# A change to a kernel

A Trainium2 kernel in Tile. Each change is traced through the code before it is run; then its result is given, and at the end why.

## The inputs

From the reference program:

~~~python
D_MODEL = 1024
BATCH = 1
SEQ = 256
DEPTH = 2
D_FF = 2816
EPS = 1e-6
Q_BLOCK = 128
NEG_INF = -1e30
MLA_HEADS = 8
MLA_NOPE_DIM = 64
MLA_ROPE_DIM = 32
MLA_V_DIM = 64
MLA_Q_RANK = 256
MLA_KV_RANK = 128
ROPE_BASE = 10000.0
DIFF_HEADS = 8
DIFF_HEAD_DIM = 32
POOL_WINDOWS = (2, 4, 8, 16)
POOL_GROUP = 128
POOL_WIDTH = POOL_GROUP * len(POOL_WINDOWS)
N_BRANCH = 3
BRANCH_WIDTH = 512
DIFF_QK = DIFF_HEADS * 2 * DIFF_HEAD_DIM
DIFF_V = DIFF_HEADS * 2 * DIFF_HEAD_DIM
GATE_WIDTH = N_BRANCH * D_MODEL
IN_SPLITS = (MLA_Q_RANK, MLA_KV_RANK, MLA_ROPE_DIM, DIFF_QK, DIFF_QK, DIFF_V, POOL_WIDTH, GATE_WIDTH)
IN_WIDTH = sum(IN_SPLITS)
HEAD_DIM = 64
D_PLE = 256
ATTN_Q_HEADS = 8
ATTN_KV_HEADS = 2
ATTN_GROUP = ATTN_Q_HEADS // ATTN_KV_HEADS
WINDOW = 128
ROPE_THETA = 500000.0
ROPE_DIM = HEAD_DIM // 4
MLSTM_HEADS = 4
MLSTM_CHUNK = 64
MLSTM_CONV = 4
GATE_CAP = 15.0
RWKV_HEADS = 4
RWKV_W_RANK = 64
RWKV_A_RANK = 64
RWKV_G_RANK = 128
RWKV_GN_EPS = 64e-5
def setup_inputs(seed=0):
    out = dict(first_inputs(seed))
    for name, value in second_inputs(seed + 1).items():
        if name != "x":
            out[name + "_2"] = value
    return out
def setup_inputs(seed=0):
    import zlib
    import numpy as np
    out = dict(_drawn_inputs(seed))
    spreads = {}
    factors = {'ffn1_norm': 2.886,
     'mla_q_norm': 8.0,
     'mla_kv_norm': 7.595,
     'diff_subln': 3.265,
     'pool_b': 3.71,
     'ffn2_norm': 3.968,
     'attn_sinks_2': 4.088,
     'mlstm_i_bias_2': 64.0,
     'rwkv_k_k_2': 34.408,
     'rwkv_ln_b_2': 8.0,
     'ln_ffn2_post_2': 3.016,
     'ln_ple_pre_2': 4.111}
    for name, (base, spread) in spreads.items():
        noise = np.random.default_rng([zlib.crc32(name.encode()), seed]).standard_normal(out[name].shape)
        drawn = base * np.exp(spread * noise) if base else spread * noise
        out[name] = __import__('jax').numpy.asarray(drawn.astype(out[name].dtype))
    for name, factor in factors.items():
        out[name] = (out[name] * factor).astype(out[name].dtype)
    return out
~~~

## The kernel

This version passes the check below. Parts that the changes do not touch are left out, as marked.

~~~python
import math
from contextlib import ExitStack, contextmanager
import numpy as np
import concourse.bass as bass
from concourse import mybir
F32 = mybir.dt.float32
F32R = mybir.dt.float32r
I32 = mybir.dt.int32
BF16 = mybir.dt.bfloat16
BF16_NP = mybir.dt.np(BF16)
AF = mybir.ActivationFunctionType
ALU = mybir.AluOpType
AX = mybir.AxisListType
PSUM = bass.MemoryType.PSUM
P = 128
T = 256
D = 1024
DFF = 2816
DEPTH = 2
CH = 2048
# ... lines 21 to 23 left out
EPS = 1e-6
# ... lines 25 to 58 left out
def layout(inp):
# ... lines 60 to 90 left out
    pair = [h for i in range(4) for h in (i, i + 4)]
    wq = w[:, :, :512].reshape(DEPTH, D, 8, 64)[:, :, pair].reshape(DEPTH, D, 512)
# ... lines 93 to 146 left out
    up = (p[None, :] > p[:, None]).astype(np.float32)
# ... lines 148 to 163 left out
    for q in range(P):
        if q % 64 < 8:
            rot[q + 8, q] = -1.0
        elif q % 64 < 16:
# ... lines 168 to 170 left out
    c["icnt"] = np.broadcast_to(np.concatenate([1.0 / np.minimum(t + 1, wd) for wd in (2, 4, 8, 16)]), (P, 64))
# ... lines 172 to 176 left out
    d["cst"] = np.ascontiguousarray(
        np.concatenate([np.asarray(c[n], np.float32) for n, _ in _const_names()], axis=1))
    d["msk"] = np.ascontiguousarray(
        np.concatenate([np.asarray(m[n]) for n, _ in _mask_names()], axis=1).astype(BF16_NP))
    return d
def two(b):
    return b.rearrange("p (a t) -> p a t", a=2)
def four(b):
    return b.rearrange("p (a t) -> p a t", a=4)
def bc(x, n):
    return x.unsqueeze(1).to_broadcast([x.shape[0], n, x.shape[1]])
class Net:
    def __init__(s, tc, ctx, A):
        s.tc, s.nc, s.A, s.n, s.tags = tc, tc.nc, A, 0, {}
# ... lines 191 to 198 stand in the diff
        s.moff, nm = _offsets(_mask_names())
        s.x = s.tile([P, 8, T], "x")
# ... lines 201 to 208 stand in the diff
        s.mhalf = s.tile([P, 16], "mhalf")
        nc.vector.memset(s.mhalf, -0.5)
    @contextmanager
    def phase(s, name, sb, ps):
        s.n += 1
        with s.tc.tile_pool(name=f"{name}_{s.n}", bufs=1, reuse_waits="tile") as a, \
                s.tc.tile_pool(name=f"{name}p_{s.n}", bufs=1, space=PSUM, reuse_waits="tile") as b:
            old = s.tags
            s.tags = {**old, **{t: (a, n) for t, n in sb.items()}, **{t: (b, n) for t, n in ps.items()}}
            yield
            s.tags = old
    def tile(s, shape, tag, dt=F32):
        s.n += 1
        pool, bufs = s.tags[tag]
        return pool.tile(shape, dt, tag=tag, name=f"{tag}_{s.n}", bufs=bufs)
    def t2(s, tag, dt=F32):
        return s.tile([P, 2, T], tag, dt)
    def ps(s, tag):
        return s.tile([P, 512], tag)
    def v(s, name, k=0, n=1):
        o, w = s.voff[name]
        return s.vec[:, o + k:o + k + n]
    def c(s, name, lo=0, hi=None):
        o, w = s.coff[name]
        return s.cst[:, o + lo:o + (w if hi is None else hi)]
# ... lines 234 to 280 stand in the diff
        s.nc.vector.tensor_scalar(v, ss, 1.0 / dim, eps, op0=ALU.mult, op1=ALU.add)
        s.nc.gpsimd.tensor_tensor(r, v, s.mhalf[:, :n], op=ALU.pow)
        return r, v
    def colsum(s, sq):
        b = s.ps("st")
        for h in range(2):
# ... lines 287 to 300 stand in the diff
        if gain is None:
            nc.scalar.activation(hi, src, AF.Copy)
            nc.vector.tensor_tensor(lo, src, hi.bitcast(F32), op=ALU.subtract)
# ... lines 304 to 309 stand in the diff
    def quad(w, i):
        if i not in w.ts:
            w.ts[i] = w.s.tile([P, min(4, w.n - 4 * i), T], w.tag, w.dt)
# ... lines 313 to 315 left out
    def pair(w, b):
        return w.quad(b // 2)[:, (b % 2) * 2:(b % 2) * 2 + 2]
class Act:
    def __init__(a, s, n, tag="act"):
        a.hi, a.lo = Wide(s, n, tag, F32R), Wide(s, n, tag, F32R)
    def __getitem__(a, k):
        return a.hi[k], a.lo[k]
class Norm:
    def __init__(n, s, gain):
        n.s, n.gain = s, gain
        n.act = Act(s, 8)
        n.acc = None
    def tile(n, k):
        if n.gain:
            n.s.split(*n.act[k], n.s.x[:, k], n.s.v(n.gain, k))
    def squares(n, b):
        s = n.s
        nc = s.nc
        sq = s.t2("sq")
        nc.scalar.activation(sq, s.x[:, 2 * b:2 * b + 2], AF.Square)
        if n.acc is not None:
            nc.vector.tensor_tensor(sq, n.acc, sq, op=ALU.add)
        n.acc = sq
    def step(n, b):
        n.tile(2 * b)
        n.tile(2 * b + 1)
        n.squares(b)
    def finish(n):
        s = n.s
        t = s.tile([P, T], "csum")
# ... lines 346 to 405 stand in the diff
        nc.vector.tensor_tensor(ga, two(g), bc(rb, 2), op=ALU.mult)
        nc.scalar.activation(ga, ga, AF.Silu)
        if j:
            u, = s.gemm([wu[j]], act, ("up",))
        nc.vector.tensor_tensor(ga, two(u), ga, op=ALU.mult)
        h = (s.t2("hh", F32R), s.t2("hl", F32R))
        s.split(h[0], h[1], ga)
        if prev is not None:
# ... lines 414 to 432 stand in the diff
    pi_ = s.tile([P, T], "row", I32)
    nc.scalar.dma_start(out=pi_, in_=pos_ap.to_broadcast([P, T]))
    ang, k, r = s.tile([P, T], "row"), s.tile([P, T], "row"), s.tile([P, T], "row")
# ... lines 436 to 441 left out
    c2 = float(np.float32(round((2 * math.pi - c1) * 2.0 ** 21) / 2.0 ** 21))
    c3 = float(np.float32(2 * math.pi - c1 - c2))
# ... lines 444 to 448 left out
    sin, cos = s.tile([P, T], "cs"), s.tile([P, T], "cs")
# ... lines 450 to 454 left out
def distances(s, pos_ap):
    nc = s.nc
    pk, pq = s.tile([P, T], "row", I32), s.tile([P, 2], "posq", I32)
    nc.scalar.dma_start(out=pk, in_=pos_ap.to_broadcast([P, T]))
    nc.scalar.dma_start(out=pq, in_=pos_ap.rearrange("o (h p) -> (o p) h", p=P))
    hk, lk = s.tile([P, T], "row"), s.tile([P, T], "row")
    hq, lq = s.tile([P, 2], "v2"), s.tile([P, 2], "r2")
    for src, hi, lo in ((pk, hk, lk), (pq, hq, lq)):
        sh = s.tile([P, T], "row", I32)[:, :src.shape[1]]
# ... lines 464 to 468 left out
    for h, o in ((1, slice(0, 256)), (0, slice(256, 384))):
        ks = slice(0, 256) if h else slice(0, 128)
        t = s.tile([P, T], "row")[:, ks]
# ... lines 472 to 476 left out
SMX = dict(mx=3, sm=3, rs=3)
# ... lines 478 to 485 left out
def transposed(s, blocks):
    nc = s.nc
    b = s.ps("PT")
    for i, a in enumerate(blocks):
        nc.tensor.transpose(b[:, i * P:(i + 1) * P], a, s.c("ident"))
    t = s.tile([P, len(blocks) * P], "pT")
    nc.scalar.activation(t, b[:, :len(blocks) * P], AF.Copy)
    return t
def mix_a(s, nrm, l, nxt):
    with s.phase("ma", dict(th=6, y=4, qk=4, cc=4, sc=3, pT=2, qm=2, lam=3, o8=2, **SMX),
                 dict(S=2, PT=2, O=1)):
        _mix_a(s, nrm, l, nxt)
# ... lines 498 to 510 stand in the diff
    cqa = (s.t2("pT", F32R), s.t2("pT", F32R))
    for k in range(2):
        s.split(cqa[0][:, k], cqa[1][:, k], cq[:, k], s.v(f"a_qn_{l}", k))
    cka = (s.tile([P, T], "row", F32R), s.tile([P, T], "row", F32R))
    s.split(cka[0], cka[1], ckv, s.v(f"a_kvn_{l}"))
    sq = s.t2("sc")
    nc.scalar.activation(sq, cq, AF.Square)
    sq1 = s.tile([P, T], "row")
    nc.vector.tensor_tensor(sq1, sq[:, 0], sq[:, 1], op=ALU.add)
    rq, _ = s.rstd(s.colsum(sq1), 2, 256)
    sq2 = s.tile([P, T], "row")
    nc.scalar.activation(sq2, ckv, AF.Square)
    rk, _ = s.rstd(s.colsum(sq2), 2, P)
    rqb, rkb = s.spread(rq, 96 ** -0.5), s.spread(rk)
    pin = s.tile([P, 4, T], "th")
    for j in range(2):
        b, = s.gemm([A["a_win"][l, 6 + j]], act)
        nc.vector.tensor_tensor(pin[:, 2 * j:2 * j + 2], two(b), r2, op=ALU.mult)
    wq, = s.weights([A["a_wuq"][l]], 2 * 768)
    qT, kT = Wide(s, 8, "qk"), Wide(s, 8, "qk")
    cos, sin = s.cs1
    for c in range(3):
        b = s.ps("S")
# ... lines 534 to 540 stand in the diff
                    nc.vector.tensor_tensor(qT[4 * c + 2 * j + e][:64], b[e * 64:e * 64 + 64, j * T:(j + 1) * T],
                                            rqb[e * 64:e * 64 + 64], op=ALU.mult)
        else:
            qr = s.t2("sc")
            nc.vector.tensor_tensor(qr, two(b), bc(rqb, 2), op=ALU.mult)
            br = s.ps("PT")
            nc.tensor.matmul(br, lhsT=s.c("rot"), rhs=qr.rearrange("p a t -> p (a t)"), start=True, stop=True)
            qs = s.t2("sc")
            nc.vector.tensor_tensor(qs, two(br), bc(sin, 2), op=ALU.mult)
            nc.vector.tensor_tensor(qr, qr, bc(cos, 2), op=ALU.mult)
            for h in range(8):
                e = slice(32 * (h % 4), 32 * (h % 4) + 32)
# ... lines 553 to 555 left out
    ks = s.tile([32, T], "row")
    nc.vector.tensor_tensor(ks, bkr[:32, :T], sin[:32], op=ALU.mult)
    nc.vector.tensor_tensor(kr, kr, cos[:32], op=ALU.mult)
# ... lines 559 to 570 stand in the diff
                                        rkb[e * 64:e * 64 + 64], op=ALU.mult)
# ... lines 572 to 578 stand in the diff
    aa = [s.tile([P, 4, T], "th"), s.tile([P, 4, T], "th")]
    pq = Act(s, 4, "th")
    cur = pin
    for st in range(4):
        sh = 1 << st
        dst = aa[st % 2]
        nc.vector.tensor_tensor(dst[:, st:, sh:], cur[:, st:, sh:], cur[:, st:, :T - sh], op=ALU.add)
        nc.vector.tensor_copy(dst[:, st:, :sh], cur[:, st:, :sh])
        m = s.tile([P, T], "row")
        nc.vector.scalar_tensor_tensor(m[:, 16:], dst[:, st, 16:], 0.5 / sh, pin[:, st, 16:], op0=ALU.mult, op1=ALU.subtract)
        nc.vector.tensor_tensor(m[:, :16], dst[:, st, :16], s.c("icnt", 16 * st, 16 * st + 16), op=ALU.mult)
        nc.vector.tensor_tensor(m[:, :16], m[:, :16], pin[:, st, :16], op=ALU.subtract)
        s.split(*pq[st], m)
        cur = dst
    for c in range(2):
# ... lines 594 to 600 stand in the diff
            nc.vector.tensor_scalar(y, b[:, j * T:(j + 1) * T], s.v(f"a_pb_{l}", g), s.v(f"a_ps_{l}", g),
                                    op0=ALU.add, op1=ALU.mult)
            s.split(*yp[g], y)
    dqk = Wide(s, 8, "cc")
    vd = []
    def proj(j):
        if j < 4:
            b, = s.gemm([A["a_win"][l, j]], act)
            nc.vector.scalar_tensor_tensor(dqk.pair(j), two(b), 32 ** -0.5 if j < 2 else 1.0, r2, op0=ALU.mult, op1=ALU.mult)
        else:
            if not vd:
                vd.append(s.tile([P, 2, 512], "cc"))
            b = s.gemm_t(A["a_win"][l, j], act)
            for h in range(2):
                nc.scalar.activation(vd[0][:, h, (j - 4) * T:(j - 3) * T], b[:, h * T:(h + 1) * T], AF.Copy,
                                     scale=nrm.r[:, h:h + 1])
    th = Wide(s, 24, "th")
    def gate(i):
        b, = s.gemm([A["a_win"][l, 8 + i]], act)
        g = th.pair(i)
        nc.vector.tensor_tensor(g, two(b), r2, op=ALU.mult)
        nc.scalar.activation(g, g, AF.Tanh, scale=0.5)
    def mla(qt):
        nk = P * (qt + 1)
        ob = s.ps("O")
        for pr in range(4):
# ... lines 627 to 636 left out
            pt = transposed(s, [sc[:, e, j * P:(j + 1) * P] for e in range(2) for j in range(qt + 1)])
# ... lines 638 to 650 left out
    lb = s.ps("st")
    nc.tensor.matmul(lb[:, :2], lhsT=s.c("ones")[:32], rhs=lp[:32], start=True, stop=True)
# ... lines 653 to 656 left out
    def diff(qt):
# ... lines 658 to 660 left out
        for j in range(4):
# ... lines 662 to 664 left out
            for e in range(2):
# ... lines 666 to 676 left out
                pt = transposed(s, [sc[:, 0, i * P:(i + 1) * P] for i in range(qt + 1)])
# ... lines 678 to 680 left out
                if hd == 7:
# ... lines 682 to 686 left out
                    r, _ = s.rstd(ss, 8, 64, tv="o8", tr="o8")
# ... lines 688 to 690 left out
                    for i in range(4):
                        nc.tensor.transpose(tb[:, i * P:(i + 1) * P], of[:, i * P:(i + 1) * P], s.c("ident"))
                    ts = slice(qt * P, (qt + 1) * P)
                    s.split(yd.hi.quad(0)[:, :, ts], yd.lo.quad(0)[:, :, ts], four(tb), nlam[:, 1:2])
# ... lines 695 to 704 left out
    for i in range(12):
        gate(i)
        for _ in range(2 if i % 2 == 0 else 1):
            next(it, None)
    for _ in it:
# ... lines 710 to 712 left out
    for n, y in ((2, yp), (0, ym), (1, yd)):
        for hf in range(2):
            w, = s.weights([A["a_wbr"][l, hf * 3 + n]])
# ... lines 716 to 722 stand in the diff
                if n == 2:
                    nc.vector.scalar_tensor_tensor(m, g, 1.0, two(bs[i]), op0=ALU.add, op1=ALU.mult)
                else:
                    t = s.t2("sc")
                    nc.vector.scalar_tensor_tensor(t, g, 1.0, two(bs[i]), op0=ALU.add, op1=ALU.mult)
                    nc.vector.tensor_tensor(m, m, t, op=ALU.add)
                if n == 1:
                    s.split(ma.hi.pair(2 * hf + i), ma.lo.pair(2 * hf + i), m, 0.5)
    def add(b, ps):
        xs = s.x[:, 2 * b:2 * b + 2]
        nc.vector.tensor_tensor(xs, xs, two(ps), op=ALU.add)
        nxt.step(b)
    b0, b1 = s.gemm([A["a_wout"][l, 0], A["a_wout"][l, 1]], ma)
    add(0, b0)
    add(1, b1)
    for j in (2, 3):
# ... lines 739 to 745 stand in the diff
    def shift(j, b):
        u, d = s.t2("ud"), s.t2("ud")
        nc.vector.tensor_tensor(u, two(b), r2, op=ALU.mult)
# ... lines 749 to 751 left out
            nc.vector.scalar_tensor_tensor(U[2 * j + i], d[:, i], s.v(f"b_mu_{l}", 2 * j + i), u[:, i], op0=ALU.mult, op1=ALU.add)
    half, omk, gam = s.tile([P, 4], "half"), s.tile([P, 2], "omk"), s.tile([P, 2, 4], "gam")
# ... lines 754 to 760 stand in the diff
    tw, sg = s.tile([P, T], "row"), s.tile([P, T], "sg")
    nc.scalar.activation(tw[:64], U[6][:64], AF.Tanh)
    nc.scalar.activation(tw[64:], U[6][64:], AF.Copy)
    nc.scalar.activation(sg, U[7], AF.Tanh, scale=0.5)
    nc.vector.tensor_scalar(sg, sg, 1.0, None, op0=ALU.add)
    yield
    bw, ba = s.ps("rw"), s.ps("rw")
# ... lines 768 to 770 left out
    lw, a = s.t2("el"), s.t2("el")
    for j in range(2):
        nc.scalar.activation(lw[:, j], bw[:, j * T:(j + 1) * T], AF.Tanh, bias=half[:, j:j + 1], scale=0.5)
        nc.scalar.activation(a[:, j], ba[:, j * T:(j + 1) * T], AF.Tanh, bias=half[:, 2 + j:3 + j], scale=0.5)
# ... lines 775 to 782 left out
    Ei, Ep = s.t2("el"), s.t2("el")
    nc.scalar.activation(Ei, L, AF.Exp, scale=-1.0)
    ep4, l4, e4 = (x.rearrange("p a (c t) -> p a c t", c=4) for x in (Ep, L, E))
    nc.vector.memset(ep4[:, :, :, 0:1], 1.0)
    for j in range(2):
        nc.scalar.activation(ep4[:, j, :, 1:], l4[:, j, :, :63], AF.Exp)
# ... lines 789 to 795 stand in the diff
        kc = s.v(f"b_kk_{l}", j)
        nc.scalar.activation(sq[:, j], U[2 + j], AF.Square, scale=kc)
        nc.vector.tensor_scalar(kk[:, j], U[2 + j], kc, None, op0=ALU.mult)
    bs = s.ps("st")
    for h in range(2):
        for j in range(2):
            nc.tensor.matmul(bs[:, (2 * h + j) * 2:(2 * h + j) * 2 + 2], lhsT=sq[:, j, h * P:(h + 1) * P], rhs=s.c("m2"),
                             start=True, stop=True)
    v8, rn = s.tile([P, 8], "t8"), s.tile([P, 8], "t8")
    nc.vector.tensor_scalar(v8, bs[:, :8], 1e-24, None, op0=ALU.max)
    nc.gpsimd.tensor_tensor(rn, v8, s.mhalf[:, :8], op=ALU.pow)
    yield
    bn = s.ps("rw")
    rx = s.tile([P, 8, 64], "ud")
    nc.vector.tensor_copy(rx, rn.unsqueeze(2).to_broadcast([P, 8, 64]))
    rxf = rx.rearrange("p a d -> p (a d)")
    for j in range(2):
        for h in range(2):
            q = (2 * h + j) * 2
            nc.tensor.matmul(bn[:, j * T + h * P:j * T + (h + 1) * P],
                             lhsT=rxf[:, q * 64:(q + 2) * 64], rhs=s.c("ident"), start=True, stop=True)
    k2 = s.t2("el")
# ... lines 818 to 820 left out
    nc.vector.tensor_tensor(kk, kk, two(bn), op=ALU.mult)
# ... lines 822 to 824 left out
    nc.vector.tensor_tensor(kk, kk, a, op=ALU.mult)
# ... lines 826 to 837 left out
    bb = s.ps("rw")
# ... lines 839 to 842 left out
    bg = s.ps("rw")
# ... lines 844 to 848 left out
        b = s.ps("rw")
        for h in range(2):
            for j in range(2):
                nc.tensor.transpose(b[:, (2 * h + j) * P:(2 * h + j + 1) * P], f(j, h), s.c("ident"))
# ... lines 853 to 857 left out
    for h in range(2):
        for j in range(2):
            for e in range(2):
                u = 4 * h + 2 * j + e
                b = s.ps("rw")
# ... lines 863 to 865 left out
                if u % 2 == 0:
                    un.append(s.tile([P, 2, 512], "ra"))
# ... lines 868 to 879 left out
        nc.vector.tensor_tensor(X[:, o], X[:, o], nb4(s.c("ident")), op=ALU.add)
        b = s.ps("rw")
        for i in range(4):
            nc.tensor.transpose(b[:, i * P:(i + 1) * P], X[:, 4 * h + i], s.c("ident"))
# ... lines 884 to 887 left out
    for st in range(5):
        for h in range(2):
            o = slice(4 * h, 4 * h + 4)
            b = s.ps("rw")
# ... lines 892 to 899 left out
                b = s.ps("rw")
# ... lines 901 to 904 left out
            b = s.ps("rw")
# ... lines 906 to 911 left out
    b = s.ps("rw")
# ... lines 913 to 917 left out
    b = s.ps("rw")
# ... lines 919 to 924 left out
    ub, yb = s.ps("rw"), s.ps("rw")
# ... lines 926 to 944 left out
            sb = s.ps("st")
# ... lines 946 to 969 left out
    yc, sq = s.tile([P, 8, 64], "el"), s.tile([P, 8, 64], "el")
    nc.vector.tensor_tensor(yc, y8, b8(mu), op=ALU.subtract)
    nc.scalar.activation(sq, yc, AF.Square)
    nc.vector.tensor_reduce(ss, sq, axis=AX.X, op=ALU.add)
    rg, _ = s.rstd(ss, 8, 64, 64e-5, "t8", "t8")
# ... lines 975 to 977 left out
    b = s.ps("rw")
    for h in range(2):
        for j in range(2):
            nc.tensor.transpose(b[:, (2 * j + h) * P:(2 * j + h + 1) * P], ycf[:, (2 * h + j) * P:(2 * h + j + 1) * P], s.c("ident"))
# ... lines 982 to 988 left out
def mlstm(s, nrm, l, rb, yh, yl):
    nc, A = s.nc, s.A
    act, r2 = nrm.act, bc(rb, 2)
    b, = s.gemm([A["b_win_if"][l]], act, width=64)
    gi, gf, one = (s.tile([4, T], "row") for _ in range(3))
# ... lines 994 to 1000 left out
    nc.scalar.activation(gf, gf, AF.Exp, scale=-15.0)
    nc.scalar.activation(gf, gf, AF.Ln, bias=1.0)
    nc.vector.memset(one, 1.0)
    G, M = s.tile([4, T], "row"), s.tile([4, T], "row")
# ... lines 1005 to 1013 left out
            nc.tensor.transpose(bt[:, (2 * i + h) * 4:(2 * i + h) * 4 + 4], x[:4, h * P:(h + 1) * P], s.c("ident")[:4, :4])
# ... lines 1015 to 1021 left out
        nc.vector.tensor_tensor(x, two(b), r2, op=ALU.mult)
# ... lines 1023 to 1030 left out
        nc.scalar.activation(t, o, AF.Tanh, scale=0.5)
# ... lines 1032 to 1039 left out
    for h in range(2):
        nc.scalar.activation(va[:, h, :, 0:64], b[:, h * T:(h + 1) * T].rearrange("p (a d) -> p a d", a=4), AF.Copy,
                             scale=nrm.r[:, h:h + 1])
# ... lines 1043 to 1045 left out
    nc.vector.tensor_tensor(so, two(bo), r2, op=ALU.mult)
    nc.scalar.activation(so, so, AF.Tanh, scale=0.5)
# ... lines 1048 to 1053 left out
        nc.tensor.matmul(bm[:, :T], lhsT=s.c("ident")[:4, hd:hd + 1].to_broadcast([4, P]), rhs=M[:4], start=True, stop=True)
# ... lines 1055 to 1084 left out
    rr, _ = s.rstd(ss, 8, 64, EPS, "t8", "t8")
    nc.vector.tensor_tensor(rr, rr, de, op=ALU.mult)
    h8 = s.tile([P, 8, 64], "sc")
    nc.vector.tensor_tensor(h8, num, rr.unsqueeze(2).to_broadcast([P, 8, 64]), op=ALU.mult)
# ... lines 1089 to 1093 left out
            nc.tensor.transpose(b[:, (2 * j + h) * P:(2 * j + h + 1) * P], nf[:, (2 * h + j) * P:(2 * h + j + 1) * P], s.c("ident"))
    nc.vector.scalar_tensor_tensor(so, so, 1.0, two(b), op0=ALU.add, op1=ALU.mult)
# ... lines 1096 to 1100 left out
def swa(s, nrm, l, rb, yh, yl):
    nc, A = s.nc, s.A
    act, r2 = nrm.act, bc(rb, 2)
# ... lines 1104 to 1111 left out
        nc.vector.tensor_tensor(x, x, bc(cos, n), op=ALU.mult)
# ... lines 1113 to 1115 left out
    nc.vector.tensor_tensor(kv, two(b), r2, op=ALU.mult)
    bv = s.ps("S")
    for h in range(2):
        nc.tensor.transpose(bv[:, h * P:(h + 1) * P], kv[:, 1, h * P:(h + 1) * P], s.c("ident"))
# ... lines 1120 to 1132 left out
    for qt in (1, 0):
        nk = P * (qt + 1)
        ob = s.ps("O")
        for i in range(4):
# ... lines 1137 to 1141 left out
            nc.vector.scalar_tensor_tensor(sc, bc(s.m("sw", 0 if qt else P, 256), 2), NEG, two(b[:, :2 * nk]),
                                           op0=ALU.mult, op1=ALU.add)
            mx, sm, es, rs = (s.tile([P, 2], "t8") for _ in range(4))
# ... lines 1145 to 1156 left out
            pt = transposed(s, [sc[:, e, j * P:(j + 1) * P] for e in range(2) for j in range(qt + 1)])
            for e in range(2):
                for j in range(qt + 1):
                    n = e * (qt + 1) + j
                    nc.tensor.matmul(ob[e * 64:e * 64 + 64, i * P:(i + 1) * P], lhsT=vt[:, j, e * 64:e * 64 + 64],
                                     rhs=pt[:, n * P:(n + 1) * P], start=j == 0, stop=j == qt, skip_group_check=True)
            if i == 3:
                ts = slice(qt * P, (qt + 1) * P)
                s.split(yh[:, :, ts], yl[:, :, ts], four(ob))
            yield
# ... lines 1167 to 1175 stand in the diff
            sw = swa(s, nrm, l, rb, y.hi.quad(0), y.lo.quad(0))
            def items():
                yield from ml
# ... lines 1179 to 1214 stand in the diff
        if done(f"b_ffn1_{l}"):
            return
        n = Norm(s, f"b_f2i_{l}")
        mix_b(s, m, l, n)
# ... lines 1219 to 1228 stand in the diff
                for b in range(4):
                    ps = s.ps("mm")
# ... lines 1231 to 1261 stand in the diff
    with ExitStack() as ctx:
        s = Net(tc, ctx, A)
# ... lines 1264 to 1268 left out
        if stop == "T":
            s.cs2 = rope_table(s, A["pos2"], s.c("invf2"))
            n = Norm(s, "b_mxi_0")
            for b in range(4):
                n.step(b)
            n.finish()
            mix_b(s, n, 0, Norm(s, "b_f2i_0"))
# ... lines 1276 to 1288 stand in the diff
                if done(f"a_ffn1_{l}"):
                    return
# ... lines 1291 to 1295 left out
                ffn_a(s, n, l, 2, m)
# ... lines 1297 to 1299 left out
        rb = s.spread(m.r)
        n = Norm(s, "b_f1i_0")
        for b in range(4):
            for k in (2 * b, 2 * b + 1):
                nc.vector.scalar_tensor_tensor(s.x[:, k], s.x[:, k], s.v("a_fin", k), rb, op0=ALU.mult, op1=ALU.mult)
            n.step(b)
        n.finish()
        if done("a_fin"):
            return
        block_b(s, n, out if stop is None else None, done)
def kernel(**inputs):
# ... lines 1311 to 1315 left out
    A = {n: nc.dram_tensor(n, v.shape, mybir.dt.from_np(v.dtype), kind="ExternalInput").ap() for n, v in arrays.items()}
# ... lines 1317 to 1322 left out
~~~

## The check

Each version is built for the chip and then run in the instruction-level simulator with its race detector on. The run must end, and the outputs must be finite and agree with the reference within bounds. A version can fail by a data race, a semaphore race, a deadlock, NaN or inf, wrong values, a read of memory that it has not written, or a refusal by the build. The simulator fills memory that was never written with NaN and refuses most reads of bytes that still belong to an earlier tile. Tile gives a tile its slot at its first write; tiles of one tag take their slots in the order in which the code first writes them, while other ready work may be reordered; a deadlock over slots is found when the kernel is built.

## Change 1, to the kernel above

~~~diff
--- before.py
+++ after.py
@@ -191,8 +191,8 @@
         nc = s.nc
         ctx.enter_context(s.phase(
             "net",
-            dict(x=1, vec=1, cst=1, msk=1, mhalf=1, cs=2, raw=2, wh=4, wl=4, act=8, sq=2, rb=3, dg=1,
-                 csum=1, pt=3, row=6, v2=4, r2=4, ev=2),
+            dict(x=1, vec=1, cst=1, msk=1, mhalf=1, cs=2, raw=2, wh=8, wl=8, act=8, sq=3, rb=3,
+                 csum=2, row=6, v2=4, r2=4),
             dict(mm=2, st=1)))
         s.voff, nv = _offsets(_vec_names())
         s.coff, ncst = _offsets(_const_names())
@@ -201,8 +201,8 @@
         s.vec = s.tile([P, nv], "vec")
         s.cst = s.tile([P, ncst], "cst")
         s.msk = s.tile([P, nm], "msk", BF16)
+        nc.sync.dma_start(out=s.vec, in_=A["vec"])
         nc.scalar.dma_start(out=s.x[:, 0:2], in_=A["xT"][:, 0:2])
-        nc.scalar.dma_start(out=s.vec, in_=A["vec"])
         nc.scalar.dma_start(out=s.x[:, 2:8], in_=A["xT"][:, 2:8])
         nc.scalar.dma_start(out=s.cst, in_=A["cst"])
         nc.scalar.dma_start(out=s.msk, in_=A["msk"])
@@ -234,47 +234,46 @@
     def m(s, name, lo=0, hi=None):
         o, w = s.moff[name]
         return s.msk[:, o + lo:o + (w if hi is None else hi)]
-    def load(s, ap, n=CH):
-        raw = s.tile([P, CH], "raw")
-        s.nc.sync.dma_start(out=raw[:, :n], in_=ap)
-        return raw
-    def weights(s, aps, n=CH, parts=2):
-        nc = s.nc
-        raws = [s.load(ap, n) for ap in aps]
+    def weights(s, aps, n=CH, parts=4, loads=1):
+        raws = [s.tile([P, CH], "raw") for _ in aps]
+        m = n // loads
+        for i in range(loads):
+            for raw, ap in zip(raws, aps):
+                s.nc.sync.dma_start(out=raw[:, i * m:(i + 1) * m], in_=ap[:, i * m:(i + 1) * m])
         m = n // parts
-        out = [[] for _ in aps]
+        out = [Weight(m) for _ in aps]
         for i in range(parts):
             for raw, o in zip(raws, out):
-                hi, lo = s.tile([P, CH // 2], "wh", F32R), s.tile([P, CH // 2], "wl", F32R)
+                hi, lo = s.tile([P, 512], "wh", F32R), s.tile([P, 512], "wl", F32R)
                 s.split(hi[:, :m], lo[:, :m], raw[:, i * m:(i + 1) * m])
-                o.append((hi, lo))
+                o.parts.append((hi, lo))
         return out
-    def mm3(s, out, w, wsl, a, start, stop):
+    def mm3(s, out, w, c, n, a, start, stop):
+        w = w.cols(c, n)
         for i, (x, y) in enumerate(((0, 0), (0, 1), (1, 0))):
-            s.nc.tensor.matmul(out, lhsT=w[x][:, wsl], rhs=a[y], start=start and i == 0,
+            s.nc.tensor.matmul(out, lhsT=w[x], rhs=a[y], start=start and i == 0,
                                stop=stop and i == 2, skip_group_check=True)
-    def mm3t(s, out, w, wsl, a, h, start, stop):
+    def mm3t(s, out, w, c, n, a, h, start, stop):
+        w = w.cols(c, n)
         for i, (x, y) in enumerate(((0, 0), (1, 0), (0, 1))):
-            s.nc.tensor.matmul(out, lhsT=a[y][:, h * P:h * P + P], rhs=w[x][:, wsl], start=start and i == 0,
+            s.nc.tensor.matmul(out, lhsT=a[y][:, h * P:h * P + P], rhs=w[x], start=start and i == 0,
                                stop=stop and i == 2, skip_group_check=True)
-    def gemm(s, aps, act, tags=("mm", "mm"), width=256):
-        ws = s.weights(aps, 8 * width)
+    def gemm(s, aps, act, tags=("mm", "mm", "mm"), width=256, loads=1):
+        ws = s.weights(aps, 8 * width, loads=loads)
         bs = [s.ps(t) for _, t in zip(aps, tags)]
         nj = -(-width // P)
         for k in range(8):
             for w, b in zip(ws, bs):
                 for j in range(nj):
                     m = min(P, width - j * P)
-                    o = (k % 4) * width + j * P
-                    s.mm3(b[:m, j * T:(j + 1) * T], w[k // 4], slice(o, o + m), act[k], k == 0 and j == 0, k == 7)
+                    s.mm3(b[:m, j * T:(j + 1) * T], w, k * width + j * P, m, act[k], k == 0 and j == 0, k == 7)
         return bs
     def gemm_t(s, ap, act, tag="mm"):
         w, = s.weights([ap])
         b = s.ps(tag)
         for k in range(8):
             for h in range(2):
-                s.mm3t(b[:, h * T:(h + 1) * T], w[k // 4], slice((k % 4) * T, (k % 4) * T + T), act[k], h,
-                       k == 0 and h == 0, k == 7)
+                s.mm3t(b[:, h * T:(h + 1) * T], w, k * T, T, act[k], h, k == 0 and h == 0, k == 7)
         return b
     def rstd(s, ss, n, dim, eps=EPS, tv="v2", tr="r2"):
         v, r = s.tile([P, n], tv), s.tile([P, n], tr)
@@ -287,14 +286,15 @@
             s.nc.tensor.matmul(b[:, h:h + 1], lhsT=sq[:, h * P:(h + 1) * P], rhs=s.c("ones", 0, 1),
                                start=True, stop=True)
         return b[:, 0:2]
+    def spread_ps(s, r):
+        b = s.ps("st")
+        for h in range(2):
+            s.nc.tensor.matmul(b[:, h * P:(h + 1) * P], lhsT=r[:, h:h + 1].to_broadcast([P, P]), rhs=s.c("ident"),
+                               start=True, stop=True)
+        return b[:, :T]
     def spread(s, r, scale=1.0, tag="rb"):
-        nc = s.nc
-        dg = s.tile([P, 2, P], "dg")
-        nc.vector.tensor_tensor(dg, bc(s.c("ident"), 2), r.unsqueeze(2).to_broadcast([P, 2, P]), op=ALU.mult)
-        b = s.ps("st")
-        nc.tensor.matmul(b[:, :T], lhsT=s.c("ones"), rhs=dg.rearrange("p a t -> p (a t)"), start=True, stop=True)
         o = s.tile([P, T], tag)
-        nc.scalar.activation(o, b[:, :T], AF.Copy, scale=scale)
+        s.nc.scalar.activation(o, s.spread_ps(r), AF.Copy, scale=scale)
         return o
     def split(s, hi, lo, src, gain=None):
         nc = s.nc
@@ -304,6 +304,13 @@
         else:
             nc.scalar.activation(hi, src, AF.Copy if isinstance(gain, float) else AF.Identity, scale=gain)
             nc.vector.scalar_tensor_tensor(lo, src, gain, hi.bitcast(F32), op0=ALU.mult, op1=ALU.subtract)
+class Weight:
+    def __init__(w, m):
+        w.m, w.parts = m, []
+    def cols(w, c, n):
+        i, o = divmod(c, w.m)
+        assert o + n <= w.m
+        return [t[:, o:o + n] for t in w.parts[i]]
 class Wide:
     def __init__(w, s, n, tag, dt=F32):
         w.s, w.n, w.tag, w.dt, w.ts = s, n, tag, dt, {}
@@ -346,60 +353,90 @@
         s.nc.vector.tensor_tensor(t, n.acc[:, 0], n.acc[:, 1], op=ALU.add)
         n.r, n.var = s.rstd(s.colsum(t), 2, D)
 class Post:
-    def __init__(p, s):
-        p.s, p.banks, p.sum = s, [None] * 4, None
-    def step(p, b, ps):
+    ORDER = (6, 0, 1, 2, 3, 4, 5, 7)
+    def __init__(p, s, gain):
+        p.s, p.gain, p.yg, p.sq, p.sum, p.n = s, gain, [None] * 4, {}, None, 0
+    def total(p, sq, stop=False):
         s = p.s
-        p.banks[b] = two(ps)
-        sq = s.t2("sq")
-        s.nc.scalar.activation(sq, p.banks[b], AF.Square)
         if p.sum is None:
             p.sum = s.ps("st")
-        for i in range(2):
-            for h in range(2):
-                s.nc.tensor.matmul(p.sum[:, h:h + 1], lhsT=sq[:, i, h * P:(h + 1) * P], rhs=s.c("ones", 0, 1),
-                                   start=b == 0 and i == 0 and h == 0, stop=b == 3 and i == 1, skip_group_check=True)
-    def finish(p, eps, gain, half, nxt, out=None):
+        for h in range(2):
+            s.nc.tensor.matmul(p.sum[:, h:h + 1], lhsT=sq[:, h * P:(h + 1) * P], rhs=s.c("ones", 0, 1),
+                               start=p.n == 0 and h == 0, stop=stop, skip_group_check=True)
+        p.n += 1
+    def step(p, o, bank):
         s = p.s
         nc = s.nc
+        if o in (6, 7):
+            p.sq[o] = s.tile([P, T], "csum")
+            nc.scalar.activation(p.sq[o], bank[:, o % 2], AF.Square)
+        elif o % 2:
+            p.sq[o // 2] = s.t2("sq")
+            nc.scalar.activation(p.sq[o // 2], bank, AF.Square)
+        if p.yg[o // 2] is None:
+            p.yg[o // 2] = s.t2("yg")
+        nc.scalar.activation(p.yg[o // 2][:, o % 2], bank[:, o % 2], AF.Copy, scale=s.v(p.gain, o))
+        if o == 3:
+            a = p.sq[0]
+            nc.vector.tensor_tensor(a, a, p.sq[1], op=ALU.add)
+            nc.vector.tensor_tensor(a[:, 0], a[:, 0], a[:, 1], op=ALU.add)
+            p.early = 6 in p.sq
+            if p.early:
+                nc.vector.tensor_tensor(a[:, 0], a[:, 0], p.sq[6], op=ALU.add)
+        if o == 5:
+            a = p.sq[2]
+            nc.vector.tensor_tensor(a[:, 0], a[:, 0], a[:, 1], op=ALU.add)
+    def finish(p, eps, half, nxt, out=None):
+        s = p.s
+        nc = s.nc
+        p.total(p.sq[0][:, 0])
+        p.total(p.sq[2][:, 0])
+        if not p.early:
+            p.total(p.sq[6])
+        p.total(p.sq[7], True)
         v, r = s.tile([P, 2], "v2"), s.tile([P, 2], "r2")
-        if isinstance(eps, float):
-            nc.vector.tensor_scalar(v, p.sum[:, 0:2], 1.0 / D, eps, op0=ALU.mult, op1=ALU.add)
-        else:
-            nc.vector.scalar_tensor_tensor(v, p.sum[:, 0:2], 1.0 / D, eps, op0=ALU.mult, op1=ALU.add)
+        nc.vector.tensor_scalar(v, p.sum[:, 0:2], 1.0 / (D * half * half), eps / (half * half), op0=ALU.mult, op1=ALU.add)
         nc.gpsimd.tensor_tensor(r, v, s.mhalf[:, :2], op=ALU.pow)
-        rb = s.spread(r, half)
-        for k in range(8):
-            t = s.tile([P, T], "pt")
-            nc.vector.scalar_tensor_tensor(t, p.banks[k // 2][:, k % 2], s.v(gain, k), rb, op0=ALU.mult, op1=ALU.mult)
-            nc.vector.tensor_tensor(s.x[:, k], s.x[:, k], t, op=ALU.add)
+        rb = s.spread_ps(r)
+        for b in range(4):
+            for i in ((slice(0, 1), slice(1, 2)) if b == 0 else (slice(0, 2),)):
+                n = i.stop - i.start
+                y, xs = p.yg[b][:, i], s.x[:, 2 * b + i.start:2 * b + i.stop]
+                nc.vector.tensor_tensor(y, y, bc(rb, n), op=ALU.mult)
+                nc.vector.tensor_tensor(xs, xs, y, op=ALU.add)
+                for k in range(i.start, i.stop):
+                    if nxt is not None:
+                        nxt.tile(2 * b + k)
             if nxt is not None:
-                nxt.tile(k)
-            if k % 2:
-                if nxt is not None:
-                    nxt.squares(k // 2)
-                if out is not None:
-                    nc.sync.dma_start(out=out[:, k - 1:k + 1], in_=s.x[:, k - 1:k + 1])
+                nxt.squares(b)
+            if out is not None:
+                nc.sync.dma_start(out=out[:, 2 * b:2 * b + 2], in_=s.x[:, 2 * b:2 * b + 2])
         if nxt is not None:
             nxt.finish()
-def ffn(s, nrm, wg, wu, wd, evac):
+def ffn(s, nrm, wg, wu, wd, evac, pre=None):
     nc = s.nc
-    rb = s.spread(nrm.r)
     act = nrm.act
     acc, prev = [], None
+    rb = None
     def down(j, h, last):
         w, = s.weights([wd[j]])
         if not acc:
             acc.extend(s.ps("acc") for _ in range(4))
-        order = [(kk, o) for o in range(8) for kk in range(2)] if last else [(kk, o) for kk in range(2) for o in range(8)]
+        order = [(kk, o) for o in Post.ORDER for kk in range(2)] if last else [(kk, o) for kk in range(2) for o in range(8)]
         for kk, o in order:
-            s.mm3(acc[o // 2][:, (o % 2) * T:(o % 2 + 1) * T], w[kk], slice(o * P, o * P + P),
+            s.mm3(acc[o // 2][:, (o % 2) * T:(o % 2 + 1) * T], w, kk * D + o * P, P,
                   (h[0][:, kk], h[1][:, kk]), j == 0 and kk == 0 and o % 2 == 0, last and kk == 1)
-            if last and kk == 1 and o % 2 == 1:
-                evac(o // 2, acc[o // 2])
+            if last and kk == 1:
+                evac(o, two(acc[o // 2]))
+    g2 = None
     for j in range(NG):
         if j == 0:
-            g, u = s.gemm([wg[j], wu[j]], act, ("mm", "up"))
+            g, u, g2 = s.gemm([wg[j], wu[j], wg[1]], act, ("mm", "up", "mm"), loads=4 if pre else 1)
+            if pre:
+                pre()
+            rb = s.spread(nrm.r)
+        elif j == 1:
+            g = g2
         else:
             g, = s.gemm([wg[j]], act)
         ga = s.t2("ga")
@@ -414,19 +451,23 @@
             down(j - 1, prev, False)
         prev = h
     down(NG - 1, prev, True)
-FFN_SB = dict(ga=3, hh=3, hl=3, t=2)
+FFN_SB = dict(ga=3, hh=3, hl=3, raw=3, wh=9, wl=9)
 FFN_PS = dict(acc=4, up=1)
-def ffn_a(s, nrm, l, f, nxt):
+def ffn_a(s, nrm, l, f, nxt, pre=None):
     nc, A = s.nc, s.A
-    with s.phase("fa", FFN_SB, FFN_PS):
-        rh = s.spread(nrm.r, 0.5)
-        def evac(b, ps):
+    with s.phase("fa", dict(t=2, **FFN_SB), FFN_PS):
+        rh = []
+        def evac(o, bank):
+            if o % 2 == 0:
+                return
+            if not rh:
+                rh.append(s.spread(nrm.r, 0.5))
             t = s.t2("t")
-            nc.vector.tensor_tensor(t, two(ps), bc(rh, 2), op=ALU.mult)
-            xs = s.x[:, 2 * b:2 * b + 2]
+            nc.vector.tensor_tensor(t, bank, bc(rh[0], 2), op=ALU.mult)
+            xs = s.x[:, o - 1:o + 1]
             nc.vector.tensor_tensor(xs, xs, t, op=ALU.add)
-            nxt.step(b)
-        ffn(s, nrm, A[f"a_wgate{f}"][l], A[f"a_wup{f}"][l], A[f"a_wdown{f}"][l], evac)
+            nxt.step(o // 2)
+        ffn(s, nrm, A[f"a_wgate{f}"][l], A[f"a_wup{f}"][l], A[f"a_wdown{f}"][l], evac, pre)
         nxt.finish()
 def rope_table(s, pos_ap, invf):
     nc = s.nc
@@ -498,13 +539,13 @@
 def _mix_a(s, nrm, l, nxt):
     nc, A = s.nc, s.A
     lam0 = 0.8 - 0.6 * math.exp(-0.3 * l)
+    act = nrm.act
+    bq, = s.gemm([A["a_win_q"][l]], act)
+    bk, = s.gemm([A["a_win_kv"][l]], act, width=160)
     rb = s.spread(nrm.r)
     r2 = bc(rb, 2)
-    act = nrm.act
-    bq, = s.gemm([A["a_win_q"][l]], act)
     cq = s.t2("sc")
     nc.vector.tensor_tensor(cq, two(bq), r2, op=ALU.mult)
-    bk, = s.gemm([A["a_win_kv"][l]], act, width=160)
     ckv, kr = s.tile([P, T], "row"), s.tile([32, T], "row")
     nc.vector.tensor_tensor(ckv, bk[:, :T], rb, op=ALU.mult)
     nc.vector.tensor_tensor(kr, bk[:32, T:], rb[:32], op=ALU.mult)
@@ -534,7 +575,7 @@
         for k in range(2):
             for j in range(2):
                 o = (2 * c + j) * P
-                s.mm3(b[:, j * T:(j + 1) * T], wq[k], slice(o, o + P), (cqa[0][:, k], cqa[1][:, k]), k == 0 and j == 0, k == 1)
+                s.mm3(b[:, j * T:(j + 1) * T], wq, k * 768 + o, P, (cqa[0][:, k], cqa[1][:, k]), k == 0 and j == 0, k == 1)
         if c < 2:
             for j in range(2):
                 for e in range(2):
@@ -559,12 +600,12 @@
     nc.vector.tensor_tensor(kr, kr, ks, op=ALU.add)
     for t in (kT.quad(0), kT.quad(1)):
         nc.vector.tensor_copy(t[64:96], bc(kr, 4))
-    wkv, = s.weights([A["a_wukv"][l]], 1024)
+    wkv, = s.weights([A["a_wukv"][l]], 1024, 2)
     for c in range(2):
         b = s.ps("S")
         for j in range(2):
             o = (2 * c + j) * P
-            s.mm3(b[:, j * T:(j + 1) * T], wkv[0], slice(o, o + P), cka, j == 0, True)
+            s.mm3(b[:, j * T:(j + 1) * T], wkv, o, P, cka, j == 0, True)
         for j in range(2):
             for e in range(2):
                 nc.vector.tensor_tensor(kT[4 * c + 2 * j + e][:64], b[e * 64:e * 64 + 64, j * T:(j + 1) * T],
@@ -572,7 +613,7 @@
     vm, vd = s.tile([P, 2, 512], "cc"), None
     for h in range(2):
         b = s.ps("S")
-        s.mm3t(b, wkv[1], slice(0, 512), cka, h, True, True)
+        s.mm3t(b, wkv, 512, 512, cka, h, True, True)
         nc.scalar.activation(vm[:, h], b, AF.Copy, scale=rk[:, h:h + 1])
     ym, yd, yp = Act(s, 4, "y"), Act(s, 4, "qk"), Act(s, 4, "y")
     wp, = s.weights([A["a_wpool"][l]], 512, 1)
@@ -594,7 +635,7 @@
         b = s.ps("S")
         for j in range(2):
             g = 2 * c + j
-            s.mm3(b[:, j * T:(j + 1) * T], wp[0], slice(g * P, g * P + P), pq[g], j == 0, True)
+            s.mm3(b[:, j * T:(j + 1) * T], wp, g * P, P, pq[g], j == 0, True)
         for j in range(2):
             g = 2 * c + j
             y = s.tile([P, T], "row")
@@ -716,7 +757,7 @@
             bs = [s.ps("S" if hf else "mm"), s.ps("S" if hf else "mm")]
             for k in range(4):
                 for o in range(4):
-                    s.mm3(bs[o // 2][:, (o % 2) * T:(o % 2 + 1) * T], w[k // 2], slice((k % 2) * 512 + o * P, (k % 2) * 512 + o * P + P),
+                    s.mm3(bs[o // 2][:, (o % 2) * T:(o % 2 + 1) * T], w, k * 512 + o * P, P,
                           y[k], k == 0 and o % 2 == 0, k == 3)
             for i in range(2):
                 g, m = th.pair(4 * n + 2 * hf + i), mg.pair(2 * hf + i)
@@ -739,7 +780,7 @@
         b, = s.gemm([A["a_wout"][l, j]], ma, ("S",))
         add(j, b)
     nxt.finish()
-def rwkv(s, nrm, l, rb, yh, yl):
+def rwkv(s, nrm, l, rb, first, yh, yl):
     nc, A = s.nc, s.A
     act, r2 = nrm.act, bc(rb, 2)
     U = Wide(s, 8, "ra")
@@ -754,7 +795,7 @@
     nc.vector.tensor_scalar(half[:, 0:2], s.v(f"b_w0_{l}", 0, 2), 0.5, None, op0=ALU.mult)
     nc.vector.tensor_scalar(half[:, 2:4], s.v(f"b_a0_{l}", 0, 2), 0.5, None, op0=ALU.mult)
     nc.vector.tensor_scalar(omk, s.v(f"b_ka_{l}", 0, 2), -1.0, 1.0, op0=ALU.mult, op1=ALU.add)
-    b3, b1 = s.gemm([A["b_win_r"][l, 3], A["b_win_r"][l, 1]], act)
+    b3, b1, b0 = first
     shift(3, b3)
     wrk = s.tile([P, 768], "ra")
     nc.sync.dma_start(out=wrk, in_=A["b_wrk"][l])
@@ -789,7 +830,7 @@
     nc.vector.tensor_copy(gam.unsqueeze(3), e4[:, :, :, 63:64])
     yield
     shift(1, b1)
-    b0, b2 = s.gemm([A["b_win_r"][l, 0], A["b_win_r"][l, 2]], act)
+    b2, = s.gemm([A["b_win_r"][l, 2]], act)
     k3 = U.pair(1)
     sq, kk = s.t2("el"), s.t2("el")
     for j in range(2):
@@ -1167,9 +1208,10 @@
 def mix_b(s, nrm, l, nxt):
     nc, A = s.nc, s.A
     with s.phase("mb", dict(ra=7, rp=4, el=6, ud=2, sg=1, half=1, omk=1, gam=1, S_=2, bdf=1, t8=12), dict(rw=2)):
+        first = s.gemm([A["b_win_r"][l, 3], A["b_win_r"][l, 1], A["b_win_r"][l, 0]], nrm.act, ("mm", "mm", "rw"))
         rb = s.spread(nrm.r)
         y = Act(s, 8)
-        rw = rwkv(s, nrm, l, rb, y.hi.pair(3), y.lo.pair(3))
+        rw = rwkv(s, nrm, l, rb, first, y.hi.pair(3), y.lo.pair(3))
         next(rw)
         with s.phase("mb1", dict(att=2, va=1, cm=1, so=1, nu=1, sink=1, km=1, vt=1, sc=3, pT=1), dict(S=1, PT=1, O=1)):
             ml = mlstm(s, nrm, l, rb, y.hi.pair(2), y.lo.pair(2))
@@ -1179,36 +1221,36 @@
                 yield from sw
             for _ in items():
                 next(rw, None)
-        with s.phase("mb2", {}, dict(accB=2)):
+        with s.phase("mb2", dict(yg=4), dict(accB=2)):
             acc = [s.ps(t) for t in ("mm", "mm", "accB", "accB")]
-            post = Post(s)
+            post = Post(s, f"b_mxo_{l}")
             for j in range(4):
                 last = j == 3
                 if last:
                     for _ in rw:
                         pass
                 w, = s.weights([A["b_wout"][l, j]])
-                order = [(kk, o) for o in range(8) for kk in range(2)] if last else [(kk, o) for kk in range(2) for o in range(8)]
+                order = [(kk, o) for o in Post.ORDER for kk in range(2)] if last else [(kk, o) for kk in range(2) for o in range(8)]
                 for kk, o in order:
-                    s.mm3(acc[o // 2][:, (o % 2) * T:(o % 2 + 1) * T], w[kk], slice(o * P, o * P + P),
+                    s.mm3(acc[o // 2][:, (o % 2) * T:(o % 2 + 1) * T], w, kk * D + o * P, P,
                           y[2 * j + kk], j == 0 and kk == 0 and o % 2 == 0, last and kk == 1)
-                    if last and kk == 1 and o % 2 == 1:
-                        post.step(o // 2, acc[o // 2])
+                    if last and kk == 1:
+                        post.step(o, two(acc[o // 2]))
                 next(rw, None)
                 next(rw, None)
-            post.finish(EPS, f"b_mxo_{l}", 1.0, nxt)
+            post.finish(EPS, 1.0, nxt)
 def ffn_b(s, nrm, l, f, nxt, fill=None):
     A = s.A
-    post = Post(s)
+    post = Post(s, f"b_f{f}o_{l}")
     ffn(s, nrm, A[f"b_wgate{f}"][l], A[f"b_wup{f}"][l], A[f"b_wdown{f}"][l], post.step)
     if fill:
         fill()
-    post.finish(EPS, f"b_f{f}o_{l}", 0.5, nxt)
+    post.finish(EPS, 0.5, nxt)
 def block_b(s, n, out, done):
     nc, A = s.nc, s.A
     for l in range(DEPTH):
         m = Norm(s, f"b_mxi_{l}")
-        with s.phase("fb", FFN_SB, FFN_PS):
+        with s.phase("fb", dict(yg=4, **FFN_SB), FFN_PS):
             ffn_b(s, n, l, 1, m)
         if l == 0:
             s.cs2 = rope_table(s, A["pos2"], s.c("invf2"))
@@ -1219,10 +1261,10 @@
         if done(f"b_mix_{l}"):
             return
         m = Norm(s, f"b_pli_{l}")
-        with s.phase("pl", dict(pj=2, pe=3, pg=2), {}):
+        with s.phase("pl", dict(pj=2), {}):
             pj = Wide(s, 8, "pj")
             def proj():
-                pt, pa = s.t2("pe"), (s.t2("pe", F32R), s.t2("pe", F32R))
+                pt, pa = s.t2("ga"), (s.t2("hh", F32R), s.t2("hl", F32R))
                 nc.sync.dma_start(out=pt, in_=A["pT"][l])
                 s.split(pa[0], pa[1], pt)
                 w, = s.weights([A["b_wpp"][l]])
@@ -1231,31 +1273,31 @@
                     for k in range(2):
                         for j in range(2):
                             o = (2 * b + j) * P
-                            s.mm3(ps[:, j * T:(j + 1) * T], w[k], slice(o, o + P), (pa[0][:, k], pa[1][:, k]), k == 0 and j == 0, k == 1)
+                            s.mm3(ps[:, j * T:(j + 1) * T], w, k * D + o, P, (pa[0][:, k], pa[1][:, k]), k == 0 and j == 0, k == 1)
                     nc.scalar.activation(pj.pair(b), two(ps), AF.Copy)
-            with s.phase("fb", FFN_SB, FFN_PS):
+            with s.phase("fb", {**FFN_SB, "yg": 4, "wh": 8, "wl": 8}, FFN_PS):
                 ffn_b(s, n, l, 2, m, proj)
             if done(f"b_ffn2_{l}"):
                 return
-            with s.phase("pg", {}, dict(pgb=4)):
-                rb = s.spread(m.r)
-                post = Post(s)
+            with s.phase("pg", dict(yg=4, pg=2), dict(pgb=4)):
+                post = Post(s, f"b_plo_{l}")
                 def gate(b, ps):
                     g = s.t2("pg")
                     nc.vector.tensor_tensor(g, two(ps), bc(rb, 2), op=ALU.mult)
                     nc.scalar.activation(g, g, AF.Tanh, scale=0.5)
                     o = pj.pair(b)
                     nc.vector.scalar_tensor_tensor(o, g, 1.0, o, op0=ALU.add, op1=ALU.mult)
-                    post.step(b, o.rearrange("p a t -> p (a t)"))
-                b0, b1 = s.gemm([A["b_wpg"][l, 0], A["b_wpg"][l, 1]], m.act)
-                gate(0, b0)
-                gate(1, b1)
-                for j in (2, 3):
-                    b, = s.gemm([A["b_wpg"][l, j]], m.act, ("pgb",))
-                    gate(j, b)
+                    for i in range(2):
+                        post.step(2 * b + i, o)
+                bs = s.gemm([A["b_wpg"][l, j] for j in range(3)], m.act, ("mm", "mm", "pgb"))
+                rb = s.spread(m.r)
+                for j in range(3):
+                    gate(j, bs[j])
+                b, = s.gemm([A["b_wpg"][l, 3]], m.act, ("pgb",))
+                gate(3, b)
                 last = l + 1 == DEPTH
                 n = None if last else Norm(s, f"b_f1i_{l + 1}")
-                post.finish(4 * EPS, f"b_plo_{l}", 1.0, n, out if last else None)
+                post.finish(4 * EPS, 1.0, n, out if last else None)
         if done(f"b_ple_{l}"):
             return
 def program(tc, A, out, stop=None):
@@ -1276,13 +1318,16 @@
             nc.sync.dma_start(out=out, in_=s.x)
             return
         n = Norm(s, "a_ffn1_0")
-        for b in range(4):
-            n.step(b)
-        n.finish()
+        for k in range(8):
+            n.tile(k)
+        def pre():
+            for b in range(4):
+                n.squares(b)
+            n.finish()
         with s.phase("A", dict(dist=1, posq=1), {}):
             for l in range(DEPTH):
                 m = Norm(s, f"a_mix_{l}")
-                ffn_a(s, n, l, 1, m)
+                ffn_a(s, n, l, 1, m, pre if l == 0 else None)
                 if l == 0:
                     s.cs1 = rope_table(s, A["pos1"], s.c("invf1"))
                     s.dist = distances(s, A["pos1"])
~~~

### Trace

1. The diff, in order.
 - `net` tags: `wh`/`wl` 8 half-size slots, `sq=3`, `csum=2`; `raw` stays 2; `dg`, `pt`, `ev` go.
 - `vec` moves to the sync queue.
 - `weights`: four parts per matrix, split loads, tiles [P, 512], with `Weight.cols` indexing. `gemm` takes three matrices.
 - `spread_ps`: two matmuls with a broadcast `lhsT`, result in `st`.
 - `Post`: evacuates to `yg`, squares in `sq`/`csum`, order 6,0..5,7.
 - `ffn`: three-matrix first gemm, `g2`, `pre`. `FFN_SB`: `raw=3, wh=9, wl=9`.
 - `_mix_a`: spread after two gemms, new weight indices.
 - `rwkv`/`mix_b`: `first`, a three-matrix gemm into `mm`, `mm`, `rw`.
 - `mb2`, `pl`, `pg`: `yg` tags, `proj` on `ga`/`hh`/`hl`, a three-matrix gemm in `pg`.
 - `program`: `tile` first, squares in `pre`.

2. Does `Weight.cols` ever cross a part? At width 256, n=2048 and m=512. Column k*256+j*128 with n=128 gives k=0..1 in part 0 and k=7 (1792, 1920) in part 3. At width 160, n=1280 and m=320; k=1, j=1 starts at 288 with 32 columns, ending at 320 exactly. At width 64, m=128, two k per part. `a_wuq`: 1536/4=384, so o=256 ends at 384. `a_wukv` with 2 parts: c=512, n=512 is all of part 1. Down: kk*1024+o*128 fits in 512s. `gemm_t`: 256s in 512. `a_wpool` is 512 in one part. Every assertion holds.

3. Is `spread_ps` right? `lhsT=r[:, h:h+1].to_broadcast([P, P])` against `ident` gives out[m,n] = r[n], the same on each partition. Two disjoint column ranges of one bank each start and stop without later accumulation, so clearing written-bits loses nothing. The product `y * rb` has one PSUM operand, on VectorE, which is legal by the Trainium skill's PSUM page.

4. Does `Post` count each square once? FFN order: o=6 squares half 0 of bank 3 into `csum`; o=1 and o=3 square banks 0 and 1; at o=3 `a` becomes their sum, halves added, plus `sq[6]`, with `early` True. o=5 folds bank 2, and o=7 squares half 1 of bank 3. `finish` totals `sq[0]`, `sq[2]`, `sq[7]`: all eight tiles. In `pg` the order is 0..7, so at o=3 `6 in p.sq` is False and `finish` adds `sq[6]`. Starts: `p.n == 0 and h == 0` clears the bank once. Scaling: v/(half²) under power −0.5 gives half·rstd. The gain is applied in the evacuation. The values agree.

5. First FFN gemm: three matrices, `raw=3`, 12 `wh` tiles in 9 slots. Loads go to three separate slots. `wh` tile 10 (matrix 0, part 3) waits for tile 1, freed by k=0,1 matmuls, which need only parts 0 of the three matrices, tiles 1 to 3. The cycle does not form. With `wh=8` in `pl`, tile 9 (matrix 2, part 2) waits for tile 1 likewise. Bank use: `mm` holds g and g2, `up` holds u; j=1 consumes g2 before j=2 asks for a new `mm`. `pre` writes `n.r` before `s.spread(nrm.r)`.

6. `mix_b` opens phase `mb` with `dict(ra=7, rp=4, el=6, ud=2, sg=1, ...)`: no `raw`, `wh` or `wl`. It is called outside `fb`, so these tags come from `net`: `raw=2, wh=8, wl=8`. Can a three-matrix gemm run on two `raw` slots?
 `first = s.gemm([A["b_win_r"][l, 3], A["b_win_r"][l, 1], A["b_win_r"][l, 0]], ...)` reaches `weights` with loads=1. The DMA loop writes raw0 to slot 0, raw1 to slot 1, and raw2 needs a release.
 Raw0 is released after its last reader, the split of part 3.
 The split loop runs `for i in range(parts): for raw, o in zip(raws, out)`. First writes of `wh` are therefore: #1 raw0 part 0, #2 raw1 part 0, #3 raw2 part 0, #4 raw0 part 1, ..., #7 raw0 part 2, #10 raw0 part 3.
 #3 reads raw2, so it waits for raw2's DMA. That DMA waits for raw0's (or raw1's) slot. Raw0's release waits for #4, #7 and #10. Tiles of one tag are first written in code order, so #4 comes after #3. Raw1 is no way out: its remaining parts are #5, #8, #11, also after #3.
 The circle is raw2 load → release of raw0 → `wh` #4 → `wh` #3 → raw2 load.

7. Could reordering of ready work open it? The splits of raw0 parts 1 to 3 read only raw0, yet each first-writes a `wh` and a `wl` tile, and that order is fixed. No other reader of raw0 exists. The older two-matrix gemms had at most two raws for two slots, so the question did not arise for them. The circle stands on every schedule.

8. The same shape recurs in `pg`: `dict(yg=4, pg=2)` has no `raw`, and `s.gemm([A["b_wpg"][l, j] for j in range(3)], ...)` asks for three raws from the `net` pair. It would meet the same circle. `block_b` comes after block A, but the build schedules the whole program, so either is found at build time.

9. The `rw` banks: b0 holds one of two slots until `shift(0, b0)`, while `bw, ba = s.ps("rw"), s.ps("rw")` precede it. The u product of that shift would have to be hoisted; its position is in left-out lines, so this stays open and is not needed.

10. Space: an FFN phase adds 3·8 + 18·2 = 60 KiB for weights, beside 18 KiB of `ga`/`hh`/`hl` and 8 KiB of `yg`, on about 107 KiB of `net` without `vec`, `cst`, `msk`. `pl` adds 8 KiB of `pj` but drops 4 KiB. The widths of the constants are left out, so no total can be formed; a refusal for space remains a lesser possibility.

11. Weighing: indices, sums and broadcasts close. The three-matrix gemm on `raw=2` in `mix_b`, and again in `pg`, leaves a cycle over slots that no ordering removes. The forecast is a deadlock found when the kernel is built.

Verdict before the run: it deadlocks (chance of passing: 10 in 100).

### Result

The version deadlocked.

~~~text
DeadlockException: Deadlock detected!
Tile raw_3214_18406 (needed by I-18409, InstDMACopy from kernel.py::242) is waiting for a slot of tag 'raw' of pool 'net_1' (bufs=2); all of that tag's slots are held by raw_3212_18404, raw_3213_18405.
If the tiles on a line above must be live at the same time, raise bufs= for their tag or give some of them another tag.
  line 1363, in kernel: with tile.TileContext(nc) as tc:
~~~

## Trying a fix

Step 6 found this fault. The message names its load: `raw_3214_18406` waits for a slot of tag `raw` in `net_1` with `bufs=2`, held by `raw_3212_18404` and `raw_3213_18405`. Step 8 names the second place, `pg`. Both three-matrix gemms need three `raw` slots.

~~~diff
--- before.py
+++ after.py
@@ -1209,5 +1209,6 @@
     nc, A = s.nc, s.A
     with s.phase("mb", dict(ra=7, rp=4, el=6, ud=2, sg=1, half=1, omk=1, gam=1, S_=2, bdf=1, t8=12), dict(rw=2)):
-        first = s.gemm([A["b_win_r"][l, 3], A["b_win_r"][l, 1], A["b_win_r"][l, 0]], nrm.act, ("mm", "mm", "rw"))
+        with s.phase("mbf", dict(raw=3), {}):
+            first = s.gemm([A["b_win_r"][l, 3], A["b_win_r"][l, 1], A["b_win_r"][l, 0]], nrm.act, ("mm", "mm", "rw"))
         rb = s.spread(nrm.r)
         y = Act(s, 8)
@@ -1280,5 +1281,5 @@
             if done(f"b_ffn2_{l}"):
                 return
-            with s.phase("pg", dict(yg=4, pg=2), dict(pgb=4)):
+            with s.phase("pg", dict(yg=4, pg=2, raw=3), dict(pgb=4)):
                 post = Post(s, f"b_plo_{l}")
                 def gate(b, ps):
~~~

Each three-matrix gemm now has three `raw` slots, so part 0 of all matrices can be split. The 24 KiB in `mbf` close before `mb1` opens, and `pg` stays smaller than the FFN phase. The main risk is `rw=2`: `b0` keeps one bank past `bn`. The other can still serve `bw`, `ba` and `bn` in turn, since `lw` releases `bw`. Left-out lines may need two at once, and the space total is not known. Chance of passing: 66 in 100.

The patched version passed the check.

The run confirms that three `raw` slots at both places end the deadlock, and that `rw=2` and the space suffice in the build; nothing ran on a chip. The patch cures the fault for the check. It gives up memory: two `net` slots of `raw` stand by unused, and `mb1` may have to wait for space that `mbf` used. The message gives `kernel.py::242`, the DMA line that all callers share, and not the caller. The order in the code settles it: tiles of one tag are first written in that order, and `mix_b` is the first caller that asks the `net` pair for three `raw` tiles, so the load that waits is its third. The `pg` line was not tested alone. The FFN's three-matrix gemm already had `raw=3`.

## Why change 1 failed

A load may reuse a slot only when the last reader of the tile in it can run without that load. Here it could not, since tiles of one tag are first written in code order, a rule of the check text, and `zip(raws, out)` puts every matrix's part 0 ahead of any later part. Before the change these calls passed at most two matrices, so two `raw` slots held every load at once.

On a chip. The build stops while the instructions are being ordered, so no program exists and nothing reaches a chip.

The trace in hindsight. The forecast was right, by the real cause. Steps 6 and 7 decided it, and they hold. Step 8's second site, `pg`, has the same shape; it was mended in the same patch, so no run shows it failing by itself. Step 9's doubt is closed: the patched version leaves `rw=2` and the place of `shift(0, b0)` alone, and it passed. Its claim that the u product "would have to be hoisted" is therefore wrong: the `lw` activations read only `bw`, so that bank can be released for `ba` while `b0` keeps the other. Step 10's doubt about space is closed too: the patched version has the same FFN phases, 24 KiB more in `mbf` and in `pg`, and it was built.

To carry over. When a call loads more tiles of one tag than before, find each caller's pool and slot count, and check that the first slot can be released before any tile that is first written ahead of its last reader needs the unloaded one.
